# A change to a kernel

A Trainium2 kernel in raw Bass. Each change is traced through the code before it is run; then its result is given, and at the end why.

## The inputs

From the reference program:

~~~python
D_MODEL = 2048
BATCH = 1
SEQ = 256
DEPTH = 1
DEC_BATCH = 1
DEC_SEQ = 32
PAST_LEN = 128
CHUNK = 64
D_CONV = 1024
CONV_WIDTH = 31
N_HEADS = 16
N_KV_HEADS = 4
HEAD_DIM = 64
GROUP = N_HEADS // N_KV_HEADS
D_ATTN = N_HEADS * HEAD_DIM
KV_DIM = N_KV_HEADS * HEAD_DIM
D_MIX = D_CONV + D_ATTN
IN_COLS = 2 * D_CONV + D_ATTN + 2 * KV_DIM
ROT_DIM = HEAD_DIM // 4
ROPE_THETA = 500000.0
WINDOW = 128
WINDOW_CHUNKS = WINDOW // CHUNK
N_MEM = 256
MEM_HEADS = 4
MEM_HEAD_DIM = 128
D_MEM = MEM_HEADS * MEM_HEAD_DIM
PEER_HEADS = 8
N_KEYS = 128
N_EXPERTS = N_KEYS * N_KEYS
PEER_DK = 256
PEER_TOPK = 16
PEER_BLOCK = 256
EPS = 1e-6
NEG = -1e30
kernel_name = "hymba_conformer_swa_peer_stream_step"
~~~

The reference program's inputs, by name, type and shape:

~~~text
x_prompt: float32 [1, 256, 2048]
x_sample: float32 [1, 32, 2048]
mem_prompt: float32 [1, 256, 2048]
cache_conv: float32 [1, 1, 30, 1024]
cache_swa_k: float32 [1, 1, 128, 4, 64]
cache_swa_v: float32 [1, 1, 128, 4, 64]
cache_mem_k: float32 [1, 1, 256, 4, 128]
cache_mem_v: float32 [1, 1, 256, 4, 128]
norm_mix_g: float32 [1, 2048]
w_in: float32 [1, 2048, 3584]
conv_dw_w: float32 [1, 31, 1024]
conv_dw_b: float32 [1, 1024]
conv_ln_g: float32 [1, 1024]
conv_ln_b: float32 [1, 1024]
swa_sinks: float32 [1, 16]
w_out: float32 [1, 2048, 2048]
norm_cross_g: float32 [1, 2048]
norm_mem_g: float32 [1, 2048]
w_cq: float32 [1, 2048, 512]
w_ck: float32 [1, 2048, 512]
w_cv: float32 [1, 2048, 512]
w_co: float32 [1, 512, 2048]
norm_ffn_g: float32 [1, 2048]
peer_wq: float32 [1, 2048, 2048]
peer_subkeys: float32 [1, 8, 2, 128, 128]
peer_u: float32 [1, 16384, 2048]
peer_v: float32 [1, 16384, 2048]
norm_final_g: float32 [2048]
~~~

## The kernel

This version passes the check below. Parts that the changes do not touch are left out, as marked.

~~~python
from contextlib import ExitStack, contextmanager
import concourse.bass as bass
import numpy as np
from concourse import mybir
F32 = mybir.dt.float32
F32R = mybir.dt.float32r
U32 = mybir.dt.uint32
ALU = mybir.AluOpType
ACT = mybir.ActivationFunctionType
AX = mybir.AxisListType
ds = bass.ds
P = 128
D = 2048
DT = D // P
NP_, NS = 256, 32
N = NP_ + NS
MEM = 256
CONV = 1024
CT = CONV // P
TAPS = 31
HIST = TAPS - 1
XW = HIST + NP_ + HIST + NS
YW = XW - HIST
S0 = HIST + NP_
# ... lines 25 to 36 left out
GLU0, VKQ0, MEM0, OUT0, CQ0, CO0, PQ0, U0, V0 = 0, 16, 28, 36, 52, 56, 60, 76, 204
SLOTS = V0 + 128
RAW = 4
AHEAD = 2
# ... lines 41 to 47 left out
TANH_K = {13: (0, 2), 14: (2, 4), 15: (4, 6), 16: (6, 8)}
SILU_K = {k + 1: t for k, t in TANH_K.items()}
CONV_HI_K = {k + 2: t for k, t in TANH_K.items()}
ROPE = (0, 2, 3, 4, 5, 1, 6, 7, 8, 9)
ROPE_EARLY = 5
# ... lines 53 to 60 stand in the diff
XROW_EVAC, HST_EVAC = 4 * XROW_IT + TURN_S + 1, 4 * HST_IT + TURN_S + 1
CO_NEXT = {8: 2}
NA = 32
NU = NP_ - NA
# ... lines 65 to 70 left out
PICKS = 32
DC = D // 512
# ... lines 73 to 104 left out
Q_GMIX, Q_GCROSS, Q_GMEM, Q_GFFN, Q_GFIN, Q_CW, Q_CB, Q_LG, Q_LB, Q_SINK = 0, 16, 32, 48, 64, 80, 328, 336, 344, 352
Q_W = 364
# ... lines 107 to 112 left out
        self.eng, self.sem, self.n, self.it = eng, sem, 0, 0
    def done(self, ins, by=1):
        ins.then_inc(self.sem, by)
        self.n += by
    def wait(self, back=0):
# ... lines 118 to 121 left out
        self.it = (i - start) * per
        yield
        assert self.n - n0 == per, (self.n - n0, per)
        self.n, self.it = n0 + per * (end - start), 0
# ... lines 126 to 140 left out
def build(nc, dr):
    swa = swa_units()
    ctx = ExitStack()
    with ctx:
        def sb(where, name, shape, dt=F32):
            return where.enter_context(nc.sbuf_tensor(name, shape, dt))
        def sem(name):
            return ctx.enter_context(nc.semaphore(name))
        cst = sb(ctx, "cst", [P, C_W])
        par = sb(ctx, "par", [P, Q_W])
        negsink = sb(ctx, "negsink", [P, 12])
        eps = sb(ctx, "eps", [P, 1])
        hT = sb(ctx, "hT", [P, DT, N])
        with ExitStack() as o:
            gfb = sb(o, "gfb", [P, D])
            sb(o, "over_xh", [P, DT * N - D])
            yout = sb(o, "yout", [P, 2, D])
        xhl = sb(ctx, "xhl", [P, DT, 2, N], F32R)
        xh, xl = xhl[:, :, 0], xhl[:, :, 1]
        xu = xhl[:].rearrange("p d a n -> p d (a n)")
        xuh, xul = xu[:, :, 0:NU], xu[:, :, NU:2 * NU]
        with ExitStack() as o:
# ... lines 163 to 169 stand in the diff
        with ExitStack() as o:
            xs = sb(o, "xs", [P, DT, NS])
        sqsum = sb(ctx, "sqsum", [P, N])
        sqt = sb(ctx, "sqt", [P, N])
# ... lines 174 to 176 left out
        gsp, hs, asp = sb(ctx, "gsp", [P, PICKS]), sb(ctx, "hs", [P, 2, PICKS]), sb(ctx, "asp", [P, PICKS])
        e = ExitStack()
        with e:
            mkvT = sb(e, "mkvT", [P, 8, MEM])
            mvtok = sb(e, "mvtok", [P, 2, MH * P])
            with ExitStack() as o:
                sqb = sb(o, "sqb", [P, 2, 2, N])
                gsb = sb(o, "gsb", [P, 3, N])
# ... lines 185 to 187 left out
            smkT = sb(e, "smkT", [P, MH, MEM])
# ... lines 189 to 191 left out
            with ExitStack() as o:
                kvT = sb(o, "kvT", [P, 4, N])
                qch = sb(o, "qch", [P, NP_ // CHUNK, 8, CHUNK])
                qsm = sb(o, "qsm", [P, 8, NS])
                glu = sb(o, "glu", [P, CT, XW])
                y = sb(o, "y", [P, CT, N])
                cacc = sb(o, "cacc", [P, 2, YW])
# ... lines 199 to 205 stand in the diff
                    small = sb(o1, "small", [P, 2, 12])
                    cprob = prob[:].rearrange("p a b -> p (a b)").rearrange("p (r c) -> p r c", r=2)
                    with ExitStack() as o2:
                        ckT = sb(o2, "ckT", [P, 2, WINDOW])
# ... lines 210 to 215 left out
        with u:
            with ExitStack() as o:
                ring = sb(o, "ring", [P, 2, D])
                xrow = sb(o, "xrow", [P, D])
            with ExitStack() as o:
                ring_a2 = sb(o, "ring_a2", [P, D])
# ... lines 222 to 226 left out
            with ExitStack() as o:
                ring_a0 = sb(o, "ring_a0", [P, D])
                xrow_a = sb(o, "xrow_a", [P, D])
# ... lines 230 to 256 left out
            with ExitStack() as o:
                ring_a1 = sb(o, "ring_a1", [P, D])
            with ExitStack() as o:
                xs4 = sb(o, "xs4", [P, DT, P // NS, NS])
            with ExitStack() as o:
                hst = sb(o, "hst", [P, D])
        ring_a = (ring_a0, ring_a1, ring_a2)
        v = ExitStack()
        with v:
            sb(v, "over_ring", [P, 3 * D])
# ... lines 267 to 271 left out
        acc = ctx.enter_context(nc.psum_tensor("acc", [P, 4, 512], F32))
        mis = ctx.enter_context(nc.psum_tensor("mis", [P, 4, 512], F32))
        kz = glu[:].rearrange("p a n -> p (a n)")[:, 0:4 * NP_].rearrange("p (g n) -> p g n", g=4)
# ... lines 275 to 277 left out
        sinks = par[:, Q_SINK:Q_SINK + 12]
        banks = [[tile[:, c, :] for c in range(DC)] for tile in (acc, mis)]
        spare = hT[:].rearrange("p a n -> p (a n)")
        part3, sres = spare[0:NS, 0:D], spare[0:NS, D:2 * D]
        ssq, sroot, srstd, stmp = sqt[:, 0:16], sqt[:, 16:20], sqt[:, 20:24], sqt[:, 24:28]
        def bcast(ap, n, axis):
            return ap.unsqueeze(axis).broadcast_to(list(ap.shape[:axis]) + [n] + list(ap.shape[axis:]))
# ... lines 285 to 291 stand in the diff
        hi_done, lo_done, slot_used = sem("hi_done"), sem("lo_done"), sem("slot_used")
        acc_free = sem("acc_free")
        split_hi, split_lo = sem("split_hi"), sem("split_lo")
        sq_done, sq_used = sem("sq_done"), sem("sq_used")
        stat_done, root_done, rstd_done = sem("stat_done"), sem("root_done"), sem("rstd_done")
        pool_own, dve_own = sem("pool_own"), sem("dve_own")
        gate_done, sig_done, sgr_done = sem("gate_done"), sem("sig_done"), sem("sgr_done")
        hist_in, cache_in, conv_dve = sem("hist_in"), sem("cache_in"), sem("conv_dve")
        hist_zero, eps_ready, early_out, top_ready = sem("hist_zero"), sem("eps_ready"), sem("early_out"), sem("top_ready")
# ... lines 301 to 305 left out
        nconv_out, kz_zero, kz_ready = sem("nconv_out"), sem("kz_zero"), sem("kz_ready")
# ... lines 307 to 328 left out
        hg_in, prod_done, ah_done, act_ready = sem("hg_in"), sem("prod_done"), sem("ah_done"), sem("act_ready")
        pv_done, fin_in = sem("pv_done"), sem("fin_in")
        fin_sq, fin_sum, fin_root, y_ready, ys_ready = sem("fin_sq"), sem("fin_sum"), sem("fin_root"), sem("y_ready"), sem("ys_ready")
        ys_out = sem("ys_out")
# ... lines 333 to 338 stand in the diff
            lo, t0, g = un["lo"], un["t0"], un["g"]
            rows = slice(lo, lo + HD)
            if un["kind"] == "prompt":
                k0, nk = un["keys"]
                return [(mis[:, k % 2, 256 * j:256 * j + nk],
                         qch[:, un["q0"] // CHUNK, t0 + 2 * j:t0 + 2 * j + 2, :].rearrange("p t q -> p (t q)"),
                         kz[:, g, k0:k0 + nk]) for j in range(2)]
# ... lines 346 to 352 left out
        def swa_result(un):
# ... lines 354 to 356 left out
            return xh[at], xl[at], src
        def sample_bank(h):
            return acc[:, h, :] if h < MH - 1 else mis[:, 1, :]
        def co_bank(m):
            return (acc, mis)[m // 4 % 2][:, m % 4, 0:N]
        SWA = dict(units=swa, sems=sw, scores=swa_scores, value=swa_value, result=swa_result, scale=HD ** -0.5)
        block = ctx.enter_context(nc.Block())
        @block.sync
        def _(sp):
            sp.dma_start(par[:], dr["par"]).then_inc(par_in, 16)
            for n in range(4):
                sp.dma_start(hT[:, 4 * n:4 * n + 4, :], dr["xT"][:, 4 * n:4 * n + 4, :]).then_inc(x_in[n], 16)
                if n == 0:
                    sp.dma_start(raw[:, 0], dr["w_mix"][0]).then_inc(raw_in[0], 16)
            sp.dma_start(raw[:, 1], dr["w_mix"][1]).then_inc(raw_in[1], 16)
            sp.dma_start(cst[:], dr["cst"]).then_inc(const_in, 16)
            for s in range(2, RAW):
                sp.dma_start(raw[:, s], dr["w_mix"][s]).then_inc(raw_in[s], 16)
            sp.dma_start(glu[:, :, S0:S0 + HIST], dr["cconv"]).then_inc(hist_in, 16)
            def stream(name, base, start, n_iters):
                with sp.Fori(start, n_iters) as i:
                    for s in range(4):
                        sp.wait_ge(slot_used, slot_no(base, i, s) - RAW + 1)
# ... lines 380 to 390 stand in the diff
                if b % 4 == 0:
                    sp.wait_ge(slot_used, MEM0 + b // 4 + 1)
                    s = b // 4
                    sp.dma_start(raw[:, s], dr["w_mem"][4 + s]).then_inc(raw_in[s], 16)
                sp.dma_start(dr["G"][b].rearrange("p j n -> p (j n)").rearrange("p (a c) -> p a c", a=4), bcast(zero[:], 4, 1)).then_inc(zero_out, 16)
            sp.dma_start(dr["ha"].rearrange("p j n -> p (j n)").rearrange("p (a c) -> p a c", a=8), bcast(zero[:], 8, 1)).then_inc(zero_out, 16)
            stream("w_out", OUT0, 0, 4)
# ... lines 398 to 408 left out
            for n in range(120, 128):
                sp.wait_ge(slot_used, U0 + n - RAW + 1)
                sp.dma_start(raw[:, n % 4], dr["u"][n]).then_inc(raw_in[n % 4], 16)
# ... lines 412 to 425 left out
            def v_iteration(i, last):
                for s in range(16):
                    b = 2 * i + s // 8
                    sp.wait_ge(slot_used, slot_no(V0, i, s, 16) - RAW + 1)
                    sp.dma_start(raw[:, s % 4], dr["v"][16 * i + s]).then_inc(raw_in[s % 4], 16)
# ... lines 431 to 446 left out
            sp.wait_ge(slot_used, V0)
# ... lines 448 to 454 left out
            sp.wait_ge(nconv_out, 32)
# ... lines 456 to 458 left out
        def _(act):
            def hi_next(base, i, s, stride=4):
                n = s + AHEAD
                act.wait_ge(raw_in[n % 4], 16 * (base // 4 + (stride // 4) * i + n // 4 + 1))
                act.activation(wh[:, n % 4], raw[:, n % 4], ACT.Copy).then_inc(hi_done, 1)
            def split(dst, src, gain):
                act.activation(dst, src, ACT.Copy, scale=gain).then_inc(split_hi, 1)
            def one(ap):
                return ap.rearrange("p a n -> p (a n)")
            def norm_root(n, src, which, count, cols=N):
                act.wait_ge(which, count)
                if n:
                    act.wait_ge(rstd_done, n)
                act.activation(root[:, 0:cols], src[:, 0:cols], ACT.Sqrt, bias=eps[:, 0:1], scale=1.0 / D).then_inc(root_done, 1)
            act.wait_ge(par_in, 16)
            for t in range(DT):
                if t % 4 == 0:
                    act.wait_ge(x_in[t // 4], 16)
                if t == 4:
                    act.wait_ge(raw_in[0], 16)
                    act.activation(wh[:, 0], raw[:, 0], ACT.Copy).then_inc(hi_done, 1)
# ... lines 480 to 492 stand in the diff
                    if s % 2 == 0:
# ... lines 494 to 513 stand in the diff
                for g in (2 * j, 2 * j + 1):
                    rows = slice(HD * (g % 2), HD * (g % 2) + HD)
                    act.activation(kz[rows, g, :], kvT[rows, 2 + j, 0:NP_], ACT.Copy).then_inc(kz_ready, 1)
            padded_keys(0)
            for n, (bank, at, ln, tiles) in enumerate(((1, 0, BAND, (3, 4)), (2, 0, P, (0, 1)), (2, 256, NS, (4, 5)), (3, 0, BAND, (1, 3)))):
                act.wait_ge(vt_done, 3 if n == 1 else 1 + n)
                nt = tiles[1] - tiles[0]
                act.activation(vtok[0:ln, tiles[0]:tiles[1], :],
                               mis[0:ln, bank, at:at + 256 * nt].rearrange("p (t c) -> p t c", t=nt), ACT.Copy).then_inc(vt_out, 1)
            def attention(A, hooks):
                S, units, n = A["sems"], A["units"], len(A["units"])
                for k in range(n + 4):
                    if k in hooks:
                        hooks[k]()
                    if 0 <= k - 3 < n:
                        un = units[k - 3]
                        act.wait_ge(S["turned"], k - 2)
                        if k >= 4:
                            act.wait_ge(S["value"], k - 3)
                        R = un["rows"]
                        for m, (a, ln, _) in enumerate(un["pieces"]):
                            last = act.activation(probT[0:ln, 2 * m:2 * m + un["subs"], 0:R],
                                                  mis[0:ln, 2, 256 * m:256 * m + P * un["subs"]].rearrange("p (j r) -> p j r", r=P)[:, :, 0:R], ACT.Copy)
                        last.then_inc(S["turnout"], 1)
                    if 0 <= k - 4 < n:
                        act.wait_ge(S["value"], k - 3)
                        dh, _, src = A["result"](units[k - 4])
                        act.activation(dh, src, ACT.Copy).then_inc(S["valhi"], 1)
                    if k < n:
                        un, r = units[k], k % 2
                        R = un["rows"]
# ... lines 545 to 547 left out
                        for j in range(un["subs"]):
                            last = act.activation(prob[0:R, k % 3, 256 * j:256 * j + un["nk"]], mis[0:R, r, 256 * j:256 * j + un["nk"]], ACT.Exp,
                                                  bias=small[0:R, r, 2 + j:3 + j], scale=A["scale"], accum_out=small[0:R, r, 6 + j:7 + j])
                        if A is SWA:
                            last = act.activation(small[:, r, 8:8 + un["subs"]], small[:, r, 4:4 + un["subs"]], ACT.Exp)
                        last.then_inc(S["prob"], 1)
            def ln_squares():
                act.wait_ge(ln_mean, 2)
                for c in range(4):
                    if c >= 2:
                        act.wait_ge(ln_used, c - 1)
                    act.activation(sqb[:, c % 2], y[:, 2 * c:2 * c + 2, :], ACT.Square).then_inc(ln_sq, 1)
            def ln_rootf():
                act.wait_ge(ln_var, 1)
                act.activation(root[:], acc[:, 1, 0:N], ACT.Sqrt, bias=eps[:, 0:1], scale=1.0 / CONV).then_inc(ln_root, 1)
            def conv_tanh(t0, t1):
# ... lines 564 to 569 left out
                act.activation(two, one(y[:, t0:t1, :]), ACT.Tanh, scale=0.5).then_inc(tanh_done, t1 - t0)
            def conv_hi(t0, t1):
                for t in range(t0, t1):
                    act.wait_ge(silu_done, t + 1)
                    act.activation(xh[:, t, :], y[:, t, :], ACT.Copy, scale=0.5).then_inc(split_hi, 1)
# ... lines 575 to 584 left out
            for h in range(2):
                act.wait_ge(vt_done, 5 + h)
                act.activation(mvtok[:, :, 2 * P * h:2 * P * h + 2 * P], mis[:, h, :].rearrange("p (m c) -> p m c", m=2),
                               ACT.Copy).then_inc(vt_out, 1)
            act.wait_ge(split_lo, DT + CT)
            act.wait_ge(slot_used, OUT0)
            act.wait_ge(early_out, 16 * 5)
            with act.Fori(0, 4) as i:
                for s in range(4):
                    hi_next(OUT0, i, s)
                    act.wait_ge(acc_free, slot_no(OUT0, i, s) + 5)
                    split(one(bh[:, ds(4 * i + s, 1), :]), one(hT[:, ds(4 * i + s, 1), :]), par[:, ds(Q_GCROSS + 4 * i + s, 1)])
            def cross_exp(h):
# ... lines 598 to 601 left out
                for t, (rows, src) in enumerate(((P, mis[:, 0, 0:MEM]), (P, mis[:, 0, MEM:2 * MEM]), (NS, sample_bank(h)[0:NS, 0:MEM]))):
                    last = act.activation(cprob[0:rows, r, MEM * t:MEM * t + MEM], src, ACT.Exp, bias=small[0:rows, r, 3 + t:4 + t],
                                          scale=P ** -0.5, accum_out=small[0:rows, r, 6 + t:7 + t])
                last.then_inc(cr["prob"], 1)
            def cross_turnout(h):
# ... lines 607 to 610 left out
                act.activation(probS[:].rearrange("p a b -> p (a b)"), sample_bank(h)[:, MEM:MEM + 2 * NS], ACT.Copy).then_inc(cr["turnout"], 1)
            def cross_hi(h):
                act.wait_ge(cr["value"], h + 1)
                act.activation(ch[:, h, :], mis[:, 3, 0:N], ACT.Copy).then_inc(cr["valhi"], 1)
# ... lines 615 to 633 left out
            for m in range(DT):
# ... lines 635 to 638 left out
                act.activation((sqt, root)[m % 2][:], hT[:, m, :], ACT.Square).then_inc(co_sq, 1)
# ... lines 640 to 662 left out
            def normal_hi():
                for j in range(DT):
                    if j % 4 == 0:
# ... lines 666 to 668 left out
                        else:
                            act.wait_ge(slot_used, U0)
# ... lines 671 to 709 left out
            act.sem_inc(gelu_done, 1)
            def row_evac(to, c, count):
                if c == 0:
                    act.wait_ge(xrow_turned, count)
                act.activation(to[:, 512 * c:512 * c + 512], mis[:, c, :], ACT.Copy).then_inc(xrow_out, 1)
            def hst_evac(s):
                if s == 0:
                    act.wait_ge(hst_turned, 1)
                act.activation(hst[0:NS, 512 * s:512 * s + 512], mis[0:NS, s, :], ACT.Copy).then_inc(hst_copied, 1)
            def four_times(count):
                act.wait_ge(xs_ready, count)
                act.activation(xs4[:], bcast(xs[:], P // NS, 2), ACT.Copy).then_inc(xs4_ready, 1)
# ... lines 722 to 751 left out
            def act_hi(b, r):
                act.wait_ge(prod_done, b + 1)
                act.activation(ah[:, r], gin[:], ACT.Copy).then_inc(ah_done, 1)
# ... lines 755 to 777 left out
            def final_root(n, rows):
                act.activation(sroot[0:rows, n:n + 1], ssq[0:rows, 12 + n:13 + n], ACT.Sqrt, bias=eps[0:rows, 0:1],
                               scale=1.0 / D).then_inc(fin_root, 1)
            act.wait_ge(part_sum, 5)
            final_root(2, NS)
            act.wait_ge(slot_used, V0)
            for n, t in enumerate((1, 0)):
                for c in range(DC):
                    act.wait_ge(pv_done, DC * n + c + 1)
                    act.activation(yout[:, t, 512 * c:512 * c + 512], banks[t][c], ACT.Square,
                                   accum_out=ssq[:, DC * t + c:DC * t + c + 1]).then_inc(fin_sq, 1)
# ... lines 789 to 791 left out
        def _(dve):
            own = Own(dve, dve_own)
            def lo_next(base, i, s, stride=4):
                n = s + AHEAD
                dve.wait_ge(hi_done, slot_no(base, i, s, stride) + AHEAD + 1)
                dve.tensor_tensor(wl[:, n % 4], raw[:, n % 4], wh[:, n % 4].bitcast(F32), ALU.subtract).then_inc(lo_done, 1)
            def slot_ready(base, i, s, stride=4):
                dve.wait_ge(slot_used, slot_no(base, i, s, stride) + 1)
# ... lines 800 to 804 left out
            def norm_recip(n, src, cols=N):
# ... lines 806 to 816 left out
                dve.tensor_tensor(r, r, t, ALU.mult).then_inc(rstd_done, 1)
                dve.wait_ge(rstd_done, n + 1)
            dve.sem_inc(acc_free, 4)
# ... lines 820 to 822 left out
            for t in range(DT):
                if t == 4:
                    dve.wait_ge(hi_done, 1)
                    dve.tensor_tensor(wl[:, 0], raw[:, 0], wh[:, 0].bitcast(F32), ALU.subtract).then_inc(lo_done, 1)
                split(xl[:, t, :], hT[:, t, :], par[:, Q_GMIX + t:Q_GMIX + t + 1], xh[:, t, :], t + 1)
            dve.wait_ge(hi_done, 2)
            dve.tensor_tensor(wl[:, 1], raw[:, 1], wh[:, 1].bitcast(F32), ALU.subtract).then_inc(lo_done, 1)
            def conv(ct, first, n0, n1):
                for n in range(n0, n1):
                    a = n % 2
                    if n == 31:
                        own.wait(0)
                        b = par[:, ds(Q_CB + ct, 1)]
                        dve.scalar_tensor_tensor(one(y[:, ds(ct, 1), 0:NP_]), cacc[:, 0, 0:NP_], b, cacc[:, 1, 0:NP_], ALU.add, ALU.add)
                        dve.scalar_tensor_tensor(one(y[:, ds(ct, 1), NP_:N]), cacc[:, 0, S0:YW], b, cacc[:, 1, S0:YW], ALU.add, ALU.add).then_inc(conv_dve, 1)
                        continue
                    x = one(glu[:, ds(ct, 1), n:n + YW])
                    w = par[:, ds(Q_CW + TAPS * ct + n, 1)]
                    if n >= 2:
                        own.wait(1)
                    elif not first:
                        dve.wait_ge(conv_dve, ct)
                    if n < 2:
                        own.done(dve.tensor_scalar(cacc[:, n, :], x, w, None, ALU.mult))
                    else:
                        own.done(dve.scalar_tensor_tensor(cacc[:, a, :], x, w, cacc[:, a, :], ALU.mult, ALU.add))
            def conv_steps(done, dealt, n):
                for m in range(done + sum(dealt[:n]), done + sum(dealt[:n + 1])):
                    if m == 0:
                        dve.wait_ge(hist_zero, 1)
                        dve.wait_ge(hist_in, 16)
# ... lines 854 to 862 stand in the diff
                    slot_ready(GLU0, i, s)
                    if s % 2 == 0:
                        if not (first and s == 0):
                            dve.wait_ge(sig_done, 2 * i + s // 2)
                        dve.tensor_tensor(gsb[:, 0, :], acc[:, s, 0:N], rstd[:, 1, :], ALU.mult).then_inc(gate_done, 1)
                        dve.wait_ge(gate_done, 2 * i + s // 2 + 1)
                        dve.sem_inc(acc_free, 1)
                    else:
                        dve.wait_ge(sgr_done, 2 * i + s // 2 + 1)
                        ct = 2 * i + s // 2
                        dve.tensor_tensor(one(glu[:, ds(ct, 1), HIST:HIST + NP_]), acc[:, s, 0:NP_], gsb[:, 2, 0:NP_], ALU.mult)
                        dve.tensor_tensor(one(glu[:, ds(ct, 1), HIST + S0:XW]), acc[:, s, NP_:N], gsb[:, 2, NP_:N], ALU.mult).then_inc(acc_free, 1)
                    conv_steps(0, GLU_CONV, 4 * i + s)
            dve.wait_ge(const_in, 16)
# ... lines 877 to 884 stand in the diff
                slot_ready(VKQ0, 0, n)
                if n < 4:
                    dve.tensor_tensor(kvT[:, s, :], acc[:, s, 0:N], rstd[:, 1, :], ALU.mult).then_inc(acc_free, 1)
                else:
                    for dst, src, r in q_parts(n - 4, acc[:, s, 0:N], rstd[:, 1, :]):
                        ins = dve.tensor_tensor(dst, src, r, ALU.mult)
                    ins.then_inc(acc_free, 1)
                if n in VKQ_ROPE:
                    rope(VKQ_ROPE[n])
                if n == MEM_DIAG:
                    dve.wait_ge(mem_sq, 2)
                    for t in range(2):
                        dve.tensor_scalar(root[:, P * t:P * t + P], ident, gsp[:, t:t + 1], None, ALU.mult).then_inc(mem_diag, 1)
                if n == MEM_RECIP:
                    norm_recip(1, mis[:, 3], MEM)
                conv_steps(sum(GLU_CONV), VKQ_CONV, n)
# ... lines 901 to 904 left out
            def rope(n):
                j = ROPE[n]
                bank = mis[:, n % TURN_BANKS, :] if n < ROPE_EARLY else acc[:, 0, :]
# ... lines 908 to 916 left out
                for x, other, sn, cs, tmp in parts:
                    ins = dve.tensor_tensor(x, x, tmp, ALU.add)
# ... lines 919 to 921 left out
            def attention(A, hooks):
                S, units, n = A["sems"], A["units"], len(A["units"])
                for k in range(n + 4):
# ... lines 925 to 930 left out
                    if k < n:
# ... lines 932 to 940 left out
                        if A is SWA:
                            c = un["sink"]
                            own.done(dve.scalar_tensor_tensor(small[:, r, 2:2 + m], small[:, r, 0:m], -A["scale"], negsink[:, c:c + m], ALU.mult, ALU.min))
                            own.wait(0)
                            dve.tensor_tensor(small[:, r, 4:4 + m], small[:, r, 2:2 + m], sinks[:, c:c + m], ALU.add).then_inc(S["negmax"], 1)
                        else:
                            dve.tensor_scalar(small[0:R, r, 2:2 + m], small[0:R, r, 0:m], -A["scale"], None, ALU.mult).then_inc(S["negmax"], 1)
                    if 0 <= k - 1 < n:
# ... lines 949 to 957 left out
                        for j in range(m):
                            p = prob[0:R, (k - 1) % 3, 256 * j:256 * j + un["nk"]]
                            last = dve.tensor_scalar(p, p, small[0:R, r, 10 + j:11 + j], None, ALU.mult)
                        last.then_inc(S["norm"], 1)
            def ln_center():
                dve.wait_ge(ln_stat, 1)
                dve.tensor_scalar(sqt[:], acc[:, 0, 0:N], 1.0 / CONV, None, ALU.mult).then_inc(ln_mean, 1)
                dve.wait_ge(ln_mean, 1)
                dve.tensor_tensor(y[:], y[:], bcast(sqt[:], CT, 1), ALU.subtract).then_inc(ln_mean, 1)
            def ln_scale():
# ... lines 968 to 971 left out
                dve.tensor_tensor(y[:], y[:], bcast(sqsum[:], CT, 1), ALU.mult).then_inc(ln_scaled, 1)
            def conv_silu(t0, t1):
                dve.wait_ge(tanh_done, t1)
                at, two = y[:, t0:t1, :], sqb[:].rearrange("p a b n -> p (a b) n")[:, t0 % 4:t0 % 4 + 2, :]
                dve.scalar_tensor_tensor(at, two, 1.0, at, ALU.add, ALU.mult).then_inc(silu_done, t1 - t0)
            def conv_lo(t0, t1):
                for t in range(t0, t1):
                    dve.wait_ge(split_hi, DT + t + 1)
                    dve.scalar_tensor_tensor(xl[:, t, :], y[:, t, :], 0.5, xh[:, t, :].bitcast(F32), ALU.mult, ALU.subtract).then_inc(split_lo, 1)
# ... lines 981 to 993 left out
            def mem_evac(m):
                slot_ready(MEM0, 0, m)
                dve.tensor_tensor(mkvT[:, m, :], acc[:, 2 + m % 2, 0:MEM], rstd[:, 0, 0:MEM], ALU.mult).then_inc(acc_free, 1)
# ... lines 997 to 1000 left out
            with dve.Fori(0, 4) as i:
                for s in range(4):
# ... lines 1003 to 1005 left out
                    dve.tensor_tensor(t, t, acc[:, s, 0:N], ALU.add).then_inc(acc_free, 1)
                    dve.wait_ge(acc_free, slot_no(OUT0, i, s) + 5)
                    split(one(bl[:, ds(4 * i + s, 1), :]), t, par[:, ds(Q_GCROSS + 4 * i + s, 1)],
                          one(bh[:, ds(4 * i + s, 1), :]), DT + CT + 4 * i + s + 1)
            def cross_query(h):
                slot_ready(CQ0, 0, h)
                dve.tensor_tensor(qcT[:, h, :], acc[:, h, 0:N], rstd[:, 0, :], ALU.mult).then_inc(acc_free, 1)
# ... lines 1013 to 1021 left out
            def cross_norm(h):
# ... lines 1023 to 1026 left out
                for t, rows in enumerate((P, P, NS)):
                    p = cprob[0:rows, r, MEM * t:MEM * t + MEM]
                    last = dve.tensor_scalar(p, p, small[0:rows, r, 9 + t:10 + t], None, ALU.mult)
# ... lines 1030 to 1249 left out
            def u_extras(n):
# ... lines 1251 to 1256 left out
                if n in TOP:
                    softmax_top(TOP[n])
                    if TOP[n] == SAMPLE_PAIR:
                        own.wait(0)
                        dve.sem_inc(routed, 1)
# ... lines 1262 to 1284 left out
            def pick_add(g):
                dve.wait_ge(pick_in[g % 2], 16 * ((PICKS + g) // 2 + 1))
                if g == 0:
                    dve.wait_ge(sgelu_done, 1)
                    dve.tensor_tensor(asp[:], hs[:, 1, :], gsp[:], ALU.mult).then_inc(sact_ready, 1)
# ... lines 1290 to 1293 left out
                dve.scalar_tensor_tensor(xrow[:], ring[:, g % 2, :], asp[:, g:g + 1], xrow[:], ALU.mult, ALU.add).then_inc(vsum_done, 1)
            def sample_sum(n):
# ... lines 1296 to 1302 left out
                if n < 4:
                    other = (sres, ring[0:NS, 0, :], ring[0:NS, 1, :], part3)[n]
                    dve.tensor_tensor(xrow[0:NS, :], xrow[0:NS, :], other, ALU.add).then_inc(part_sum, 1)
# ... lines 1306 to 1351 left out
            for n, t in enumerate((1, 0)):
                dve.wait_ge(fin_sq, DC * n + DC)
                dve.tensor_reduce(ssq[:, 12 + t:13 + t], ssq[:, DC * t:DC * t + DC], AX.X, ALU.add).then_inc(fin_sum, 1)
# ... lines 1355 to 1360 left out
        def _(pe):
            def product(out, w, mh, ml, n, before=None, freed=None):
                wr, blocks = w
                for j in range(n):
# ... lines 1365 to 1367 left out
                    pe.matmul(out, wh[:, wr, b, :], mh(j), start=(j == 0), stop=False)
                    pe.matmul(out, wh[:, wr, b, :], ml(j), start=False, stop=False)
                    ins = pe.matmul(out, wl[:, wr, b, :], mh(j), start=False, stop=(j == n - 1))
# ... lines 1371 to 1373 left out
            def slot(base, i, s, mh, ml, cols=N, before=None, stride=4, freed=None):
                g = slot_no(base, i, s, stride)
                pe.wait_ge(lo_done, g + 1)
                pe.wait_ge(acc_free, g + 1)
                product(acc[:, s % 4, 0:cols], (s % 4, lambda j: j), lambda j: mh[:, j, 0:cols], lambda j: ml[:, j, 0:cols],
                        DT, before, freed).then_inc(slot_used, 1)
            def u_slot(i, s, first=False):
                g = slot_no(U0, i, s)
                pe.wait_ge(lo_done, g + 1)
                pe.wait_ge(acc_free, g + 1)
                for j in range(DT):
                    if first:
                        pe.wait_ge(split_lo, 3 * DT + CT + j + 1)
                    pe.matmul(acc[:, s, 0:2 * NU], wh[:, s, j, :], xu[:, j, 0:2 * NU], start=(j == 0), stop=False)
                    ins = pe.matmul(acc[:, s, 0:NU], wl[:, s, j, :], xuh[:, j, :], start=False, stop=(j == DT - 1))
                ins.then_inc(slot_used, 1)
# ... lines 1390 to 1394 left out
                        ins = pe.matmul(mis[:, bank, 0:cols], ones, sqb[:, n % 2, j, 0:cols], start=(c == 0 and j == 0), stop=(c == 7 and j == 1))
                    ins.then_inc(sq_used, 1)
            slot(GLU0, 0, 0, xh, xl, before=lambda j: pe.wait_ge(split_lo, j + 1))
            pe.wait_ge(const_in, 16)
# ... lines 1399 to 1407 stand in the diff
                    pe.wait_ge(acc_free, VKQ0 + 4 + 2 + j + 1)
                    if n >= TURN_BANKS:
                        pe.wait_ge(rope_done, n - TURN_BANKS + 1)
                else:
                    pe.wait_ge(acc_free, VKQ0 + 4 + max(9, 2 + j + 1))
                    pe.wait_ge(rope_done, n)
                bank = mis[:, n % TURN_BANKS, :] if n < ROPE_EARLY else acc[:, 0, :]
                if j < 2:
                    ins = pe.matmul(bank[:, 0:N], rotm, kvT[:, 2 + j, :], start=True, stop=True)
                else:
                    pe.matmul(bank[:, 0:NP_], rotm, qch[:, :, j - 2, :], start=True, stop=True)
# ... lines 1419 to 1431 stand in the diff
                    pe.wait_ge(mem_diag, 2)
                    for t in range(2):
                        ins = pe.matmul(mis[:, 3, P * t:P * t + P], ones, root[:, P * t:P * t + P], start=True, stop=True)
                    ins.then_inc(mem_stat, 1)
            pe.wait_ge(rstd_done, 2)
# ... lines 1437 to 1443 left out
            def attention(A, hooks, fill):
                S, units, n = A["sems"], A["units"], len(A["units"])
                for k in range(n + 3):
# ... lines 1447 to 1462 left out
                    if 0 <= k - 2 < n:
                        un, r = units[k - 2], (k - 2) % 3
                        R = un["rows"]
# ... lines 1466 to 1484 left out
            def ln_sum():
                pe.wait_ge(ln_added, 1)
                pe.matmul(acc[:, 0, 0:N], ones, sqsum[:], start=True, stop=True).then_inc(ln_stat, 1)
# ... lines 1488 to 1492 left out
            def mem_part(m, part):
                if part == 0:
                    pe.wait_ge(raw_in[m % 4], 16 * (MEM0 // 4 + m // 4 + 1))
                    pe.wait_ge(acc_free, MEM0 + m + 3)
# ... lines 1497 to 1500 left out
                if part == 3:
                    ins.then_inc(slot_used, 1)
            def out_half(s):
                pe.wait_ge(lo_done, OUT0 + s + 1)
                pe.wait_ge(split_lo, DT + CT)
# ... lines 1506 to 1513 left out
            def out_rest(s):
# ... lines 1515 to 1518 left out
                ins.then_inc(slot_used, 1)
            def turn_values(h):
                if h == 0:
                    pe.wait_ge(sw["prob"], len(swa))
                pe.wait_ge(acc_free, MEM0 + 4 + 6 + 2 * h)
# ... lines 1524 to 1544 left out
            def cross_scores(h):
                pe.wait_ge(acc_free, CQ0 + h + 5)
# ... lines 1547 to 1553 left out
                pe.matmul(sample_bank(h)[0:NS, 0:MEM], qcT[:, h, NP_:N], smkT[:, h, :], start=True, stop=True).then_inc(cr["score"], 1)
# ... lines 1555 to 1614 left out
            pe.wait_ge(lo_done, CO0 + 1)
# ... lines 1616 to 1624 left out
            pe.wait_ge(lo_done, CO0 + 2)
# ... lines 1626 to 1630 left out
            for m in range(6, DT):
                if m % 4 == 0:
                    pe.wait_ge(lo_done, CO0 + m // 4 + 1)
# ... lines 1634 to 1636 left out
            def normed(j):
                pe.wait_ge(split_lo, 2 * DT + CT + j + 1)
# ... lines 1639 to 1651 left out
            def scores(i, s, first):
                pe.wait_ge(acc_free, slot_no(PQ0, i, s) + 5)
# ... lines 1654 to 1693 left out
            def residual():
                pe.wait_ge(hst_copied, 4)
                for t in (1, 0):
                    for d in range(DT):
                        if t == 0 and d % 4 == 0:
                            pe.wait_ge(acc_free, V0 + 1 + d // 4)
# ... lines 1700 to 1703 left out
            def v_iteration(i, last=False):
                for s in range(16):
# ... lines 1706 to 1709 left out
                    pe.wait_ge(lo_done, g + 1)
                    if last and s == 15:
                        for t in (1, 0):
                            tok = slice(P * t, P * t + P)
                            for c in range(DC):
                                wt = slice(4 * c, 4 * c + 4)
                                pe.matmul(banks[t][c], ah[:, r, j, tok], wh[:, s % 4, wt, :].rearrange("p a n -> p (a n)"), start=False, stop=False)
                                pe.matmul(banks[t][c], al[:, r, j, tok], wh[:, s % 4, wt, :].rearrange("p a n -> p (a n)"), start=False, stop=False)
                                pe.matmul(banks[t][c], ah[:, r, j, tok], wl[:, s % 4, wt, :].rearrange("p a n -> p (a n)"),
                                          start=False, stop=True).then_inc(pv_done, 1)
                        continue
                    for t in (1, 0):
                        tok = slice(P * t, P * t + P)
                        for ap, w in ((ah, wh), (al, wh), (ah, wl)):
# ... lines 1724 to 1726 left out
                    ins.then_inc(slot_used, 1)
            v_iteration(0)
            with pe.Fori(1, NBLK // 2 - 1) as i:
                v_iteration(i)
            v_iteration(NBLK // 2 - 1, last=True)
        @block.gpsimd
        def _(pool):
# ... lines 1734 to 1737 left out
            pool.memset(glu[:, :, 0:HIST], 0.0).then_inc(hist_zero, 1)
            for n in range(8):
                if n % 2 == 0:
                    pool.wait_ge(x_in[n // 2], 16)
                if n >= 2:
# ... lines 1743 to 1769 stand in the diff
            pool.dma_start(vtok[0:BAND_S, 5, :], dr["cv"][BAND_S - NS:WINDOW]).then_inc(cache_in, 16)
            pool.memset(zero[:], 0.0).then_inc(zeroed, 1)
            pool.wait_ge(conv_dve, CT)
            own.wait(0)
            pool.tensor_tensor(sqsum[:], sqsum[:], y[:, CT - 1, :], ALU.add).then_inc(ln_added, 1)
# ... lines 1775 to 1780 left out
            for c in range(1, 4):
                pool.wait_ge(ln_sq, c + 1)
                if c == 1:
                    own.done(pool.tensor_tensor(sqacc[:], sqb[:, 0], sqb[:, 1], ALU.add))
                    own.wait(0)
                    pool.sem_inc(ln_used, 2)
                else:
                    own.wait(0)
                    own.done(pool.tensor_tensor(sqacc[:], sqacc[:], sqb[:, c % 2], ALU.add))
            own.wait(0)
            pool.sem_inc(ln_added, 1)
            pool.wait_ge(ln_scaled, 1)
            for t in range(CT):
                pool.tensor_scalar(y[:, t, :], y[:, t, :], par[:, Q_LG + t:Q_LG + t + 1], par[:, Q_LB + t:Q_LB + t + 1],
                                   ALU.mult, ALU.add).then_inc(tanh_in, 1)
            own.done(pool.memset(sqsum[:], 0.0))
            pool.wait_ge(silu_done, CT)
            pool.dma_start(smkT[:], dr["smkT"]).then_inc(smem_in, 16)
            pool.dma_start(smv[:], dr["smv"]).then_inc(smem_in, 16)
            pool.wait_ge(acc_free, OUT0 + 4)
            pool.dma_start(dr["mkvT"], mkvT[:]).then_inc(early_out, 16)
            with pool.Fori(0, 4) as i, own.loop(i, 0, 4, 8):
                for s in range(4):
                    t = one(hT[:, ds(4 * i + s, 1), :])
                    pool.wait_ge(acc_free, slot_no(OUT0, i, s) + 5)
# ... lines 1806 to 1810 left out
            pool.sem_inc(sq_done, 1)
            pool.wait_ge(stat_done, 1)
            own.done(pool.memset(sqsum[:], 0.0))
            pool.wait_ge(slot_used, CO0)
            pool.dma_start(skT[:], dr["skT"]).then_inc(sk_in, 16)
            for m in range(DT):
# ... lines 1817 to 1821 left out
                pool.tensor_tensor(sqsum[:], sqsum[:], (sqt, root)[m % 2][:], ALU.add).then_inc(co_sq_used, 1)
            pool.wait_ge(co_sq_used, DT)
            pool.sem_inc(sq_done, 1)
            pool.wait_ge(slot_used, PQ0)
            pool.wait_ge(rstd_done, 4)
            for a in range(4):
                pool.tensor_tensor(xn[:, 4 * a:4 * a + 4, :], hT[:, 4 * a:4 * a + 4, 0:NP_], bcast(rstd[:, 1, 0:NP_], 4, 1), ALU.mult).then_inc(xn_ready, 1)
# ... lines 1829 to 1929 left out
def kernel(x_prompt, x_sample, mem_prompt, cache_conv, cache_swa_k, cache_swa_v, cache_mem_k, cache_mem_v,
# ... lines 1931 to 1946 left out
    glu = slots(a).reshape(2, CT, P, DT, P)[::-1].transpose(1, 0, 2, 3, 4).reshape(2 * CT, P, DT, P)
    w_mix = np.concatenate([glu, slots(v), slots(k), slots(q[:, order])])
# ... lines 1949 to 1952 left out
    par = np.concatenate(
# ... lines 1954 to 1974 left out
    dr = {n: nc.dram_tensor("in_" + n, x.shape, F32, kind="ExternalInput").ap() for n, x in host.items()}
    for n, shape in outs.items():
        dr[n] = nc.dram_tensor("out_" + n, shape, F32, kind="ExternalOutput").ap()
# ... lines 1978 to 1994 left out
~~~

## The check

Each version is built for the chip and then run in the instruction-level simulator with its race detector on. The run must end, and the outputs must be finite and agree with the reference within bounds. A version can fail by a data race, a semaphore race, a deadlock, NaN or inf, wrong values, a read of memory that it has not written, or a refusal by the build. The simulator fills memory that was never written with NaN and refuses most reads of bytes that still belong to an earlier tile.

## Change 1, to the kernel above

~~~diff
--- before.py
+++ after.py
@@ -53,8 +53,10 @@
 VKQ_TURN = {4: 0, 6: 1, 7: 2, 8: 3, 9: 4}
 VKQ_ROPE = {5: 0, 7: 1, 8: 2, 9: 3, 10: 4}
 TURN_BANKS = 3
-GLU_CONV = (0, 0, 4, 8, 9, 9, 9, 9, 8, 8, 8, 8, 8, 8, 8, 8)
-VKQ_CONV = (14, 13, 15, 14, 15, 12, 14, 12, 13, 12, 4, 6)
+GLU_CONV = (0, 0) + 14 * (12,)
+VKQ_CONV = (10, 10, 10, 10, 10, 7, 9, 6, 6, 6, 0, 4)
+SUM0, SUM1 = 4, 28
+POOL_SUMS = {20: 2, 21: 3, 22: 4, 26: 5, 27: 6}
 MEM_DIAG, MEM_STAT, MEM_RECIP = 6, 8, 10
 RSTD = (1, 0, 0, 1, 0)
 XROW_IT, HST_IT, TURN_S = 29, 30, 1
@@ -163,7 +165,8 @@
             raw = sb(o, "raw", [P, RAW, DT, P])
         wl = sb(ctx, "wl", [P, RAW, DT, P], F32R)
         with ExitStack() as o:
-            memr, memT = sb(o, "memr", [P, 2, D]), sb(o, "memT", [P, DT, MEM])
+            sb(o, "over_wh", [P, 2 * DT * P])
+            memT = sb(o, "memT", [P, DT, MEM])
         wh = sb(ctx, "wh", [P, RAW, DT, P], F32R)
         root = sb(ctx, "root", [P, N])
         rstd = sb(ctx, "rstd", [P, 2, N])
@@ -199,7 +202,7 @@
             with ExitStack() as o:
                 sb(o, "over_B", [P, 2 * DT * N])
                 with ExitStack() as o1:
-                    xg = sb(o1, "xg", [P, DT, N])
+                    memr = sb(o1, "memr", [P, 2, D])
                 with ExitStack() as o1:
                     prob = sb(o1, "prob", [P, 3, 512])
                     probT = sb(o1, "probT", [P, 4, P])
@@ -285,7 +288,8 @@
         const_in, par_in = sem("const_in"), sem("par_in")
         mem_in = [sem(f"mem_in{n}") for n in range(4)]
         x_in = [sem(f"x_in{n}") for n in range(4)]
-        xg_ready = sem("xg_ready")
+        neg_done = sem("neg_done")
+        sum_in = [sem(f"sum_in{n}") for n in range(4)]
         mem_sq, mem_ready, mem_stat, mem_diag = sem("mem_sq"), sem("mem_ready"), sem("mem_stat"), sem("mem_diag")
         memr_in = [sem(f"memr_in{n}") for n in range(2)]
         raw_in = [sem(f"raw_in{n}") for n in range(RAW)]
@@ -333,6 +337,8 @@
         out_done = sem("out_done")
         def slot_no(base, i, s, stride=4):
             return base + stride * i + s
+        def high_slot(n):
+            return n % 4 if n < VKQ0 + 8 else n % 2
         def mem_step(part):
             return MEM_STEPS[part]
         def swa_scores(k, un):
@@ -380,11 +386,17 @@
                         sp.dma_start(raw[:, s], dr[name][4 * i + s]).then_inc(raw_in[s], 16)
             stream("w_mix", GLU0, 1, 5)
             sp.wait_ge(slot_used, VKQ0)
-            for n in range(4):
-                sp.dma_start(memT[:, 4 * n:4 * n + 4, :], dr["memT"][:, 4 * n:4 * n + 4, :]).then_inc(mem_in[n], 16)
+            sp.wait_ge(acc_free, VKQ0 + 4)
+            sp.wait_ge(hist_zero, 1)
+            sp.wait_ge(hist_in, 16)
+            sp.dma_start(dr["nconv_p"], glu[:, :, NP_:NP_ + HIST]).then_inc(nconv_out, 16)
+            sp.dma_start(dr["nconv_s"], glu[:, :, XW - HIST:XW]).then_inc(nconv_out, 16)
             for n in range(2):
                 sp.dma_start(memr[:, n], dr["mem_rows"][:, n]).then_inc(memr_in[n], 16)
             stream("w_mix", GLU0, 5, 7)
+            sp.wait_ge(slot_used, VKQ0 + 8)
+            for n in range(4):
+                sp.dma_start(memT[:, 4 * n:4 * n + 4, :], dr["memT"][:, 4 * n:4 * n + 4, :]).then_inc(mem_in[n], 16)
             stream("w_mem", MEM0, 0, 1)
             sp.wait_ge(zeroed, 1)
             for b in range(NBLK):
@@ -480,13 +492,16 @@
                 split(xh[:, t, :], hT[:, t, :], par[:, Q_GMIX + t:Q_GMIX + t + 1])
             act.wait_ge(raw_in[1], 16)
             act.activation(wh[:, 1], raw[:, 1], ACT.Copy).then_inc(hi_done, 1)
-            def glu_iteration(i, first=False, last=False):
+            def both_halves(n):
+                act.wait_ge(raw_in[n % 4], 16 * (n // 4 + 1))
+                act.activation(wh[:, high_slot(n)], raw[:, n % 4], ACT.Copy).then_inc(hi_done, 1)
+                act.activation(wl[:, n % 4], raw[:, n % 4], ACT.Copy, scale=-1.0).then_inc(neg_done, 1)
+            def glu_iteration(i, first=False):
                 for s in range(4):
-                    if not (last and s >= 4 - AHEAD):
+                    if first and s < SUM0 - AHEAD:
                         hi_next(GLU0, i, s)
-                    if last:
-                        for t in range(4 * s, 4 * s + 4):
-                            act.activation(xg[:, t, :], hT[:, t, :], ACT.Copy, scale=par[:, Q_GMIX + t:Q_GMIX + t + 1]).then_inc(xg_ready, 1)
+                    else:
+                        both_halves(slot_no(GLU0, i, s) + AHEAD)
                     if first and s == 0:
                         act.wait_ge(eps_ready, 1)
                         norm_root(0, mis[:, 2], sq_used, 8)
@@ -494,20 +509,29 @@
                         act.wait_ge(gate_done, 2 * i + s // 2 + 1)
                         act.activation(gsb[:, 1, :], gsb[:, 0, :], ACT.Sigmoid).then_inc(sig_done, 1)
             glu_iteration(0, True)
-            with act.Fori(1, 3) as i:
+            for i in (1, 2, 3):
                 glu_iteration(i)
-            glu_iteration(3, last=True)
-            act.wait_ge(lo_done, VKQ0)
-            act.sem_inc(hi_done, OUT0 - VKQ0)
-            for n in range(4):
+            def memory_gain(n):
                 act.wait_ge(mem_in[n], 16)
                 for m in range(4 * n, 4 * n + 4):
                     ins = act.activation(memT[:, m, :], memT[:, m, :], ACT.Copy, scale=par[:, Q_GMEM + m:Q_GMEM + m + 1])
                 ins.then_inc(mem_ready, 1)
-            for n in range(2):
-                act.wait_ge(memr_in[n], 16)
-                act.activation(memr[:, n], memr[:, n], ACT.Square, accum_out=gsp[:, n:n + 1]).then_inc(mem_sq, 1)
-            norm_root(1, mis[:, 3], mem_stat, 1, MEM)
+            for n in range(VKQ0 + 2, SUM1):
+                if n >= VKQ0 + 10:
+                    act.wait_ge(slot_used, n - 1)
+                both_halves(n)
+                if n == VKQ0 + 3:
+                    for t in range(2):
+                        act.wait_ge(memr_in[t], 16)
+                        act.activation(memr[:, t], memr[:, t], ACT.Square, accum_out=gsp[:, t:t + 1]).then_inc(mem_sq, 1)
+                if n == VKQ0 + 9:
+                    memory_gain(0)
+                    memory_gain(1)
+                if n == VKQ0 + 10:
+                    norm_root(1, mis[:, 3], mem_stat, 1, MEM)
+                    memory_gain(2)
+                    memory_gain(3)
+            act.sem_inc(hi_done, OUT0 - SUM1)
             def padded_keys(j):
                 act.wait_ge(kz_zero, 1)
                 act.wait_ge(rope_done, ROPE.index(j) + 1)
@@ -854,9 +878,9 @@
                     if m % 32 == 0:
                         dve.wait_ge(acc_free, GLU0 + 4 + 2 * (m // 32) + 2)
                     conv(m // 32, m < 32, m % 32, m % 32 + 1)
-            def glu_iteration(i, first=False, last=False):
+            def glu_iteration(i, first=False):
                 for s in range(4):
-                    if not (last and s >= 4 - AHEAD):
+                    if first and s < SUM0 - AHEAD:
                         lo_next(GLU0, i, s)
                     if first and s == 0:
                         norm_recip(0, mis[:, 2])
@@ -877,8 +901,8 @@
             glu_iteration(0, first=True)
             for i in (1, 2, 3):
                 dve.wait_ge(acc_free, GLU0 + 4 + 4 * i)
-                glu_iteration(i, last=i == 3)
-            dve.sem_inc(lo_done, OUT0 - VKQ0)
+                glu_iteration(i)
+            dve.sem_inc(lo_done, OUT0 - SUM0)
             dve.wait_ge(acc_free, VKQ0 + 4)
             def vkq(n):
                 s = n % 4
@@ -1399,9 +1423,19 @@
             squares(0, 2, N)
             for s in range(1, 4):
                 slot(GLU0, 0, s, xh, xl)
-            with pe.Fori(1, 4) as i:
-                for s in range(4):
-                    slot(GLU0, i, s, xh, xl)
+            def sum_slot(n):
+                s, h = n % 4, high_slot(n)
+                pe.wait_ge(hi_done, n + 1)
+                pe.wait_ge(acc_free, n + 1)
+                for j in range(DT):
+                    pe.matmul(acc[:, s, 0:N], wh[:, h, j, :], xh[:, j, :], start=(j == 0), stop=False)
+                    pe.matmul(acc[:, s, 0:N], wh[:, h, j, :], xl[:, j, :], start=False, stop=False)
+                pe.wait_ge(sum_in[s], 16 * (n // 4))
+                for j in range(DT):
+                    ins = pe.matmul(acc[:, s, 0:N], wl[:, s, j, :], xh[:, j, :], start=False, stop=(j == DT - 1))
+                ins.then_inc(slot_used, 1)
+            for n in range(SUM0, VKQ0):
+                sum_slot(n)
             def turn(n):
                 j = ROPE[n]
                 if n < ROPE_EARLY:
@@ -1419,13 +1453,7 @@
                     ins = pe.matmul(bank[:, NP_:N], rotm, qsm[:, j - 2, :], start=True, stop=True)
                 ins.then_inc(rot_done, 1)
             for n in range(12):
-                pe.wait_ge(raw_in[n % 4], 16 * (VKQ0 // 4 + n // 4 + 1))
-                pe.wait_ge(acc_free, VKQ0 + n + 1)
-                for j in range(DT):
-                    if n == 0 and j % 4 == 0:
-                        pe.wait_ge(xg_ready, j + 4)
-                    ins = pe.matmul(acc[:, n % 4, 0:N], raw[:, n % 4, j, :], xg[:, j, :], start=(j == 0), stop=(j == DT - 1))
-                ins.then_inc(slot_used, 1)
+                sum_slot(VKQ0 + n)
                 if n in VKQ_TURN:
                     turn(VKQ_TURN[n])
                 if n == MEM_STAT:
@@ -1743,27 +1771,33 @@
                     pool.wait_ge(sq_used, n - 1)
                 src = hT[:, 2 * n:2 * n + 2, :]
                 pool.tensor_tensor(sqb[:, n % 2], src, src, ALU.mult).then_inc(sq_done, 1)
-            with pool.Fori(0, 4) as i:
-                for s in range(2):
-                    n = 2 * i + s
-                    pool.wait_ge(sig_done, n + 1)
-                    pool.wait_ge(acc_free, GLU0 + 4 + 2 * n)
-                    if s == 0:
-                        pool.wait_ge(rstd_done, 1)
-                    pool.tensor_tensor(gsb[:, 2, :], gsb[:, 1, :], rstd[:, 1, :], ALU.mult).then_inc(sgr_done, 1)
-            pool.wait_ge(acc_free, VKQ0 + 4)
-            pool.wait_ge(hist_zero, 1)
-            pool.wait_ge(hist_in, 16)
-            pool.dma_start(dr["nconv_p"], glu[:, :, NP_:NP_ + HIST]).then_inc(nconv_out, 16)
-            pool.dma_start(dr["nconv_s"], glu[:, :, XW - HIST:XW]).then_inc(nconv_out, 16)
-            pool.wait_ge(nconv_out, 32)
-            pool.wait_ge(conv_dve, 3)
-            pool.memset(kz[:], 0.0).then_inc(kz_zero, 1)
-            for t in range(1, CT - 1):
+            def add_raw(n):
+                pool.wait_ge(neg_done, n - SUM0 + 1)
+                pool.dma_start(wl[:, n % 4], dr["w_mix"][n], accum_op=ALU.add).then_inc(sum_in[n % 4], 16)
+            for n in range(8):
+                if 2 * n + 2 >= SUM0:
+                    add_raw(2 * n + 2)
+                pool.wait_ge(sig_done, n + 1)
+                pool.wait_ge(acc_free, GLU0 + 4 + 2 * n)
+                if n == 0:
+                    pool.wait_ge(rstd_done, 1)
+                pool.tensor_tensor(gsb[:, 2, :], gsb[:, 1, :], rstd[:, 1, :], ALU.mult).then_inc(sgr_done, 1)
+                if 2 * n + 3 >= SUM0:
+                    add_raw(2 * n + 3)
+            def conv_sum(t):
                 pool.wait_ge(conv_dve, t + 1)
                 if t > 1:
                     own.wait(0)
                 own.done(pool.tensor_tensor(sqsum[:], y[:, 0, :] if t == 1 else sqsum[:], y[:, t, :], ALU.add))
+            for n in range(VKQ0 + 2, SUM1):
+                add_raw(n)
+                if n == VKQ0 + 3:
+                    pool.wait_ge(nconv_out, 32)
+                    pool.wait_ge(conv_dve, 3)
+                    pool.memset(kz[:], 0.0).then_inc(kz_zero, 1)
+                    conv_sum(1)
+                if n in POOL_SUMS:
+                    conv_sum(POOL_SUMS[n])
             pool.wait_ge(slot_used, MEM0)
             pool.dma_start(ckT[:], dr["ckT"]).then_inc(cache_in, 16)
             pool.dma_start(vtok[NS:BAND_S, 4, :], dr["cv"][0:BAND_S - NS]).then_inc(cache_in, 16)
~~~

### Trace

1. Hunks in order.
- Constants: conv dealing tables, SUM0=4, SUM1=28, POOL_SUMS.
- Layout: memT sits over wh slots 2 and 3; memr takes xg's place; xg is gone.
- Semaphores: xg_ready out, neg_done and sum_in[4] in. high_slot added.
- SP: nconv stores move here from Pool; memT loads move after stream 5..7, behind slot_used 24.
- ACT: both_halves for slots 4..27; the memory work is spread inside that loop.
- DVE: lo_next only for slots 2 and 3; one jump of lo_done.
- PE: sum_slot for 4..27, with xh/xl instead of raw times xg.
- Pool: accumulating DMA add_raw into wl, conv_sum interleaved.

2. Conv tables. GLU is 14*12=168; VKQ is 50+7+9+6+6+6+0+4=88. The total is 256=8*32, as with the old 112+144. Tile t starts at m=32t and waits `acc_free` 6+2t. m=24..35 comes at n=4, when acc_free is 9 and tile 1 needs 8. m=160 comes at n=15, needs 16 and has 20. DVE never waits on its own future.

3. Aliasing. `raw` is allocated in a stack that closes just before `wl = sb(ctx, "wl", ...)` of equal size, so wl[s] and raw[s] are the same bytes. both_halves(n) therefore reads raw into wh, then negates in place, rounded to F32R: wl = -hi. `accum_op=ALU.add` with w_mix[n] gives raw - hi, the old lo. The arithmetic is right if negative rounding mirrors positive.

4. Are raw and wl refills ordered? Raw n+4 waits slot_used n+1. slot_used n+1 follows sum_slot(n), which waited `sum_in[s]` 16*(n//4) and so the DMA, which waited neg_done n-3, hence ACT's reads. n=4: sum_in[0]>=16, first DMA. n=16: sum_in[0]>=64, fourth DMA (4, 8, 12, 16). n=27: sum_in[3]>=96, sixth. Two adds on one sum_in are never in flight together, since n+4 needs raw n+4, which needs slot n finished. The count of 16 is thus unambiguous.

5. Accumulating DMA legality. It is issued from gpsimd; the Trainium skill's DMA page puts accumulate and cast on SWDGE only, and warns of other accesses to the same bytes while an accumulate is in flight. Between the neg_done wait and sum_in nobody else touches wl[s]. Rows are 2048 fp32, the stated CCE maximum. Whether accumulate combined with the F32-to-F32R cast is accepted by the build is not stated; no printed line refuses it.

6. The pair in both_halves: instruction one reads raw[s], instruction two overwrites the same bytes on the same engine with no wait. Is that a hazard? It is write-after-read only; the second also reads each element before writing it. The skill's PSUM page calls the ScalarE queue strict FIFO, and the stale case measured on the Vector page is read-after-write. DVE's conv does guard a similar reuse with `dve.wait_ge(conv_dve, ct)`, so the detector's view of this pair carries some doubt. Likely no value goes wrong.

7. high_slot. Slots 24..27 use wh 0,1,0,1. n=24: raw_in[0] implies slot_used>=21, so slot 20 is done with wh0. n=26: `act.wait_ge(slot_used, n - 1)` is 25, so slot 24 is done. n=27 needs 26, so slot 25 is done. memT takes wh 2 and 3, last read by slots 22 and 23; SP waits slot_used 24. 2*DT*P=4096=DT*MEM, an exact fit.

8. memr. over_B is 9216, against kvT..cacc of 1152+2048+256+2784+2304+636=9180, so memr lies past them in xg's place, 4096 against 4608. It is read by ACT at n=19. Later users include prob and ckT; ckT waits slot_used 28. mem_sq to mem_diag to PE's MEM_STAT after slot 24 puts the square before that.

9. Semaphore totals. hi_done: 2+2+24=28, then +8=36=OUT0. lo_done: 4+32=36. The early jump of lo_done reaches no consumer, as slots 4..27 wait hi_done instead, and out_half wants 37.

10. Deadlock in the GLU part. Pool n=1: add_raw(4) needs ACT both_halves(4) at i=0,s=2, after the first sigmoid (gate_done 1). Raw 4 needs slot_used 1. Then sgr 2, then add_raw(5). Middle, n=4: add_raw(10), ACT at i=2,s=0, raw 10 needs slot_used 7. PE slot 7 needs acc_free 8, the evacuation of slot 3, which needs sgr_done 2: past. n=7: add_raw(16) needs slot_used 13; slot 12 needs acc_free 13, evacuation of slot 8. No edge points forward.

11. Deadlock in VKQ. SP waits acc_free 20 before raw 20; DVE reaches it after slot 15, and slot 15's add is earlier on Pool. ACT at n=19 waits memr, issued under the same conditions. Pool at n=19 waits nconv_out 32, now SP's, and conv_dve 3, with 168 steps already giving 5. ACT at n=25 waits mem_in, needing slot_used 24: slots up to 23 already have both halves, and their adds on Pool wait nothing later. ACT at n=26 needs slot 24 and mem_stat, which needs mem_diag from vkq(6), which needs slot 22 and mem_sq. PE slot 27 follows memory_gain(3). DVE vkq(10) waits root_done, already set by ACT at n=26. No cycle.

12. Pool sums. Tiles 1..6 appear once each: 1 at n=19, then 20:2, 21:3, 22:4, 26:5, 27:6. Tile 5 needs m=192, reached in vkq(2) (198); tile 6 needs 224, reached in vkq(5) (225). Neither needs a slot whose add comes later. Tile 7 follows the CT wait.

13. kz memset over glu: 1024 columns lie in tiles 0..2; conv_dve 3 and nconv_out 32 both precede it. The nconv stores read glu after acc_free 20 and hist_in, so written data.

14. xh/xl are now read through slot 27. Who overwrites them? conv_hi comes after all eight convs, the last in vkq(11), after slot_used 28. swa_result follows attention's value products, after PE's VKQ loop. Both are ordered.

15. memory stats: root is diag-written by DVE, read by PE, then written by ACT's `norm_root(1, ...)` after mem_stat. mis bank 3 is read by ACT only after mem_stat.

16. Precision: VKQ moves from raw fp32 products to the three-term split already used for GLU; the lo*lo loss is tiny. The bodies of rope and norm_recip are left out, so their scratch cannot be checked against the moved sums.

17. Weighing: no certain fault was found. The riskiest access is the accumulate DMA into wl, closed by `pool.wait_ge(neg_done, n - SUM0 + 1)` before it and `pe.wait_ge(sum_in[s], 16 * (n // 4))` after it. Remaining doubts are the unguarded same-engine overwrite in both_halves and the build's view of a casting accumulate. The forecast is a pass.

Verdict before the run: it passes the check (chance of passing: 73 in 100).

### Result

The version failed with a semaphore race.

~~~text
SemaphoreRace: Activation (I-852) increments semaphore 125:hi_done from 28 to 36 and is not ordered after PE (I-8021)'s wait for it >= 27, which can be met by Activation (I-833) (incremented it to 27) and also by this update: on hardware the wait may pass after either.
~~~

## Trying a fix

The message sets three instructions side by side: PE's wait `hi_done >= 27`, made by `sum_slot(26)`, Activation I-833, which brings the count to 27, and Activation I-852, which lifts it from 28 to 36. I-852 is `act.sem_inc(hi_done, OUT0 - SUM1)`, 36 - 28 = 8. It is a sequencer increment, so it may fire while earlier ACTIVATEs are in flight. The old `act.wait_ge(lo_done, VKQ0)` stood before the old jump; the change removed it, since `lo_done` no longer follows these copies. The last slots' waits can thus be met by the jump before the copy has landed. The jump must come after all 28 counted increments. A wait for `hi_done` itself at `SUM1` supplies that without tying ACT to PE. The printed `lo_done` jump follows `slot_ready` waits, so slots 0 to 3 are over.

~~~diff
--- before.py
+++ after.py
@@ -532,4 +532,5 @@
                     memory_gain(2)
                     memory_gain(3)
+            act.wait_ge(hi_done, SUM1)
             act.sem_inc(hi_done, OUT0 - SUM1)
             def padded_keys(j):
~~~

Slots 0 to 27 give exactly 28 increments of `hi_done`, all issued by ACT before the new wait, so it must end and adds no cycle. The jump to 36 is then ordered after every increment that PE's waits count. What remains is a second fault so far hidden: the in-place negation over `raw`, the accumulating DMA into `wl`, or scratch use in left-out lines. Those weigh more than the patched line. Chance of passing: 80 in 100.

The patched version passed the check.

The pass confirms that waiting for the 28 counted copies removes the race, and that no second fault shows; no chip run was made. The patch cures the fault: ACT only waits for its own last `wh` copy before going on, and the whole change stays. A jump ordered after PE's waits for slots 26 and 27 would also be safe.

## Why change 1 failed

For a wait for at least a count, an uncounted increment is safe when it is ordered after the wait, and also when it is ordered after the increments that the wait counted. The passing run bears out the second, since the patched version still does not make ACT wait for PE at the jump.

ACT's last wait on PE, `slot_used` 26 at n=27, shows only slot 25 done, so slots 26 and 27 had neither order.

The Trainium skill's PSUM page says a sequencer-only instruction can increment while earlier engine work is in flight. A jump of 8 from 27 gives 35, enough for slot 27's wait for 28 before its `wh` copy lands; so the order was missing on a chip too, though no run on a chip is shown.

Before the change, `act.wait_ge(lo_done, VKQ0)` protected the jump: DVE's subtractions, the consumers, had waited for each of the 16 copies, so both orders held.

The trace in hindsight. Step 9 went wrong. It added "2+2+24=28, then +8=36=OUT0" and stopped at the total. It asked whether the early `lo_done` jump reaches a consumer, but never asked that of `hi_done`, although the same step says slots 4..27 "wait hi_done instead".

It was assumed that a right final value makes a jump safe. The question was whether the jump follows either PE's last waits or the copies that they count. The diff deletes `act.wait_ge(lo_done, VKQ0)` just above the old jump, and no step listed what that wait had ordered.

Step 17's "no certain fault" rests on this gap. The lines behind its two doubts, the overwrite in `both_halves` and the casting accumulate, are unchanged in the patched version, which passed. The 256 conv steps and the 96 for `sum_in[3]` recount correctly.

To carry over. When a change touches the waits on a semaphore that has a bulk `sem_inc`, or the lines that guard that jump, check for each smaller wait that the jump is ordered either after the wait or after the increments which the wait counts; program order behind the engine's own compute instructions and a matching total do not show that.
